# A change to a kernel

A Trainium2 kernel in raw Bass. Each change is traced through the code before it is run; then its result is given, and at the end why.

## The inputs

From the reference program:

~~~python
D_MODEL = 1024
BATCH = 1
SEQ = 1024
DEPTH = 2
DEC_BATCH = 8
DEC_SEQ = 4
PAST_LEN = 2048
PAGE_SIZE = 128
D_MIX = D_MODEL
H_A = 4
W_A = (3 * D_MIX) // 8
DV_A = W_A // H_A
DK_A = DV_A // 2
CHUNK_A = 128
POOL_WINDOWS = (2, 4, 8, 16)
G_B = 4
W_B = D_MIX // 4
CG_B = W_B // G_B
POOL_HIST = 15
DH_C = 64
W_C = D_MIX - W_A - W_B
H_C = W_C // DH_C
Q_BLOCK = 128
D_FF = 4 * D_MODEL
EPS = 1e-6
FGATE_BIAS_C = 3.0
IN_SIZES = (H_A * DK_A, H_A * DK_A, W_A, H_A, H_A, W_A, W_B, W_C, W_C, W_C, H_C)
N_IN = H_A * DK_A * 2 + W_A * 2 + H_A * 2 + W_B + W_C * 3 + H_C
kernel_name = "hymba_mlstm_pool_fox_decode_step"
_drawn_inputs = setup_inputs
def setup_inputs(seed: int = 0) -> dict:
    key = jax.random.key(seed)
    ks = jax.random.split(key, 26)
    f32 = jnp.float32
    def nrm(k, shape, s):
        return jax.random.normal(k, shape, f32) * s
    n_pages = PAST_LEN // PAGE_SIZE
    n_phys = (5 * DEC_BATCH * n_pages + 3) // 4
    page_table = jax.random.permutation(ks[0], n_phys)[:DEC_BATCH * n_pages].reshape(DEC_BATCH, n_pages).astype(jnp.int32)
    off_fa = col_offset(4)
    off_fc = col_offset(10)
    gate_off = jnp.zeros((N_IN,), f32)
    gate_off = gate_off.at[off_fa:off_fa + H_A].set(jnp.linspace(3.0, 6.0, H_A))
    gate_off = gate_off.at[off_fc:off_fc + H_C].set(FGATE_BIAS_C)
    return {
        "x_prompt": nrm(ks[1], (BATCH, SEQ, D_MODEL), 1.0),
        "x_sample": nrm(ks[2], (DEC_BATCH, DEC_SEQ, D_MODEL), 1.0),
        "c_prompt": nrm(ks[3], (BATCH, D_MODEL), 1.0),
        "c_sample": nrm(ks[4], (DEC_BATCH, D_MODEL), 1.0),
        "cache_k": nrm(ks[5], (DEPTH, n_phys, PAGE_SIZE, H_C, DH_C), 1.0),
        "cache_v": nrm(ks[6], (DEPTH, n_phys, PAGE_SIZE, H_C, DH_C), 1.0),
        "cache_logf": jax.nn.log_sigmoid(nrm(ks[7], (DEPTH, n_phys, PAGE_SIZE, H_C), 1.0) + FGATE_BIAS_C),
        "page_table": page_table,
        "state_C": nrm(ks[8], (DEPTH, DEC_BATCH, H_A, DV_A, DK_A), 0.1),
        "state_n": nrm(ks[9], (DEPTH, DEC_BATCH, H_A, DK_A), 0.1),
        "state_m": nrm(ks[10], (DEPTH, DEC_BATCH, H_A), 0.5),
        "state_pool": nrm(ks[11], (DEPTH, DEC_BATCH, POOL_HIST, W_B), 1.0),
        "w_ada": nrm(ks[12], (DEPTH, D_MODEL, 6 * D_MODEL), 0.5 * D_MODEL ** -0.5),
        "b_ada": nrm(ks[13], (DEPTH, 6 * D_MODEL), 0.02),
        "g_norm1": 1.0 + nrm(ks[14], (DEPTH, D_MODEL), 0.05),
        "g_norm2": 1.0 + nrm(ks[15], (DEPTH, D_MODEL), 0.05),
        "w_in": nrm(ks[16], (DEPTH, D_MODEL, N_IN), D_MODEL ** -0.5),
        "b_in": nrm(ks[17], (DEPTH, N_IN), 0.02) + gate_off[None, :],
        "g_head_a": 1.0 + nrm(ks[18], (DEPTH, H_A, DV_A), 0.05),
        "w_pool": nrm(ks[19], (DEPTH, G_B, CG_B, CG_B), CG_B ** -0.5),
        "s_pool": 1.0 + nrm(ks[20], (DEPTH, W_B), 0.1),
        "w_out": nrm(ks[21], (DEPTH, D_MIX, D_MODEL), D_MIX ** -0.5),
        "w_up": nrm(ks[22], (DEPTH, D_MODEL, D_FF), D_MODEL ** -0.5),
        "w_down": nrm(ks[23], (DEPTH, D_FF, D_MODEL), D_FF ** -0.5),
        "g_final": 1.0 + nrm(ks[24], (D_MODEL,), 0.05),
    }
def setup_inputs(seed=0):
    import zlib
    import numpy as np
    out = dict(_drawn_inputs(seed))
    spreads = {}
    factors = {'cache_logf': 4.945, 'g_head_a': 8.0, 's_pool': 3.16}
    for name, (base, spread) in spreads.items():
        noise = np.random.default_rng([zlib.crc32(name.encode()), seed]).standard_normal(out[name].shape)
        drawn = base * np.exp(spread * noise) if base else spread * noise
        out[name] = __import__('jax').numpy.asarray(drawn.astype(out[name].dtype))
    for name, factor in factors.items():
        out[name] = (out[name] * factor).astype(out[name].dtype)
    return out
~~~

## The kernel

This version passes the check below. Parts that the changes do not touch are left out, as marked.

~~~python
import numpy as np
import concourse.bass as bass
from concourse import mybir
from concourse.alu_op_type import AluOpType as ALU
F32, F32R, I32 = mybir.dt.float32, mybir.dt.float32r, mybir.dt.int32
ACT = mybir.ActivationFunctionType
AXX = mybir.AxisListType.X
P = 128
LAYERS, DM, DFF = 2, 1024, 4096
SEQ, NB, NT = 1024, 8, 4
NS = NB * NT
TOK = SEQ + NS
NCH, CW = 3, TOK // 3
KT = DM // P
CH = SEQ // P
TT = CH + 1
HA, DK, DV = 4, 48, 96
HC, DH = 6, 64
# ... lines 19 to 21 left out
FF_GROUPS = DFF // DM
EPS = 1e-6
BIG = 1e30
QA, KA, VA, GT, OA, U, QC, KC, VC, NF = 0, 2, 4, 7, 8, 11, 13, 16, 19, 22
SH1, SC1, G1, SH2, SC2, G2 = range(0, 48, 8)
# ... lines 27 to 32 left out
CONST, NCONST = columns([("ident", P), ("tri", P), ("ones", P), ("head", HC * P), ("pair", 2 * P), ("rep", 32),
                         ("block", NS), ("later", NT), ("batch", NB), ("count", 2 * 16), ("width", 2),
                         ("scale", NF), ("eps", 1), ("fold", 9), ("pick", HC * NT), ("own", HC)])
PARAM, NPARAM = columns([("b_in", NF), ("b_ada", 48), ("g1", KT), ("g2", KT), ("head", 3), ("pool", 2),
                         ("wpool", 2 * P), ("m0", NB)])
def trunk(nc, xT, cT, consts, suffix, params, g_final, w_ada, w_in, w_out, w_ff, state, hist, kv, lfT, pages,
# ... lines 39 to 46 left out
    def tile(name, shape, offset, dt=F32):
        made[name] = made.get(name, 0) + 1
        assert made[name] == 1
        return nc.alloc_sbuf_tensor_at(name, shape, dt, offset=offset)
    ROW = TOK * 4
    con = tile("con", [P, NCONST], region(NCONST * 4))
    par = tile("par", [P, NPARAM], region(NPARAM * 4))
    mod = tile("mod", [P, 48, 9], region(48 * 9 * 4))
    cs = tile("cs", [P, KT, 9], region(KT * 9 * 4))
    gfin = tile("gfin", [P, KT], region(KT * 4))
    ptab = tile("ptab", [1, NB * PAGES], region(NB * PAGES * 4), I32)
    pcol = tile("pcol", [P, 1], region(4), I32)
    aH0, aL0 = region(KT * ROW), region(KT * ROW)
    F0 = region(NF * ROW)
    T0 = region(4 * ROW + 128)
    W0 = region(24576)
    assert T0 == F0 + NF * ROW
    aH = tile("aH", [P, KT, TOK], aH0, F32R)
    aL = tile("aL", [P, KT, TOK], aL0, F32R)
    F = tile("F", [P, NF, TOK], F0)
    x = tile("x", [P, KT, TOK], F0)
    hH = tile("hH", [P, KT, TOK], F0 + KT * ROW, F32R)
    hL = tile("hL", [P, KT, TOK], F0 + 2 * KT * ROW, F32R)
    raw = [tile(f"raw{s}", [P, KT, P], W0 + 4096 * s) for s in range(2)]
    whi = [tile(f"whi{s}", [P, KT, P], W0 + 4096 * (2 + s), F32R) for s in range(2)]
    wlo = [tile(f"wlo{s}", [P, KT, P], W0 + 4096 * (4 + s), F32R) for s in range(2)]
    wada = [tile(f"wada{s}", [P, KT, 256], W0 + 8192 * s) for s in range(3)]
    work = [tile(f"work{s}", [P, TOK], W0 + ROW * s) for s in range(5)]
    ev = [tile(f"ev{s}", [P, TOK], T0 + ROW * r) for s, r in enumerate((2, 3, 0))]
    res = tile("res", [P, NB, NT], T0 + 4 * ROW)
    PS = nc.alloc_psum_tensor("PS", [P, 8, 512], F32)
    sems = []
    def sem(name):
        s = nc.alloc_semaphore(name)
        sems.append(s)
        return s
    def c(name, rows=P):
        return con[0:rows, CONST[name]]
    def pr(name):
        return par[:, PARAM[name]]
    ident = con[:, CONST["ident"]]
    def three(ap):
        return ap.rearrange("p (c n) -> p c n", c=NCH)
    def banks(s):
        return PS[:, 3 * s:3 * s + 3, 0:CW]
    def per_token(ap):
        n = ap.shape[0]
        return ap.rearrange("p (b o) -> p b o", o=1).to_broadcast([n, NB, NT])
    def chain_on(eng, done, base=0):
        n = [0]
        def link(ins):
            n[0] += 1
# ... lines 99 to 104 stand in the diff
    i_g = [sem(f"start_gathered{l}") for l in range(LAYERS)]
    pages_n = lfT.shape[0] // LAYERS
    HP = HC * PG
# ... lines 108 to 111 left out
    with nc.Block() as block:
# ... lines 113 to 136 left out
        def _(pool):
            nc.gpsimd.memset(seg[:], 1.0).then_inc(i_seg, 1)
            nc.gpsimd.memset(none[:], 0.0).then_inc(i_seg, 1)
            pool.wait_ge(i_pg, 16)
            for l in range(LAYERS):
                pool.indirect_dma_start(out=Glf[l][:].rearrange("p h n -> p (h n)"), out_offset=None, in_=lfT,
                                        in_offset=bass.IndirectOffsetOnAxis(ap=pcol[:], axis=0),
                                        element_offset=l * pages_n * HP).then_inc(i_g[l], 16)
        @block.scalar
# ... lines 146 to 151 stand in the diff
            for l in range(LAYERS):
                pe.wait_ge(i_scan, l + 1)
                nc.tensor.matmul(PS[:, l, 0:HC], suf[:], Glf[l][:, :, PG - 1], start=True, stop=True).then_inc(i_off, 1)
        @block.vector
        def _(dve):
# ... lines 157 to 159 left out
            for l in range(LAYERS):
                dve.wait_ge(i_g[l], 16)
                g = Glf[l][:].rearrange("p h n -> p (h n)")
                nc.vector.tensor_tensor_scan(g, seg[:].rearrange("p h n -> p (h n)"), g, 0.0, ALU.mult, ALU.add).then_inc(i_scan, 1)
            for l in range(LAYERS):
                dve.wait_ge(i_off, l + 1)
                o = PS[:, l, 0:HC].rearrange("p (h o) -> p h o", o=1).to_broadcast([P, HC, PG])
                nc.vector.tensor_tensor(Glf[l][:], Glf[l][:], o, ALU.add).then_inc(i_sum, 1)
# ... lines 168 to 173 stand in the diff
        loaded = [sem(f"ada_loaded{s}") for s in range(3)]
        done, taken, folded, moved, lp = sem("ada_done"), sem("ada_taken"), sem("ada_folded"), sem("ada_moved"), sem("ada_params")
        padded = sem("ada_padded")
        N = 24
        with nc.Block() as block:
            @block.sync
            def _(sp):
                sp.dma_start(par[:], params[bass.ds(l, 1)].rearrange("a p n -> (a p) n")).then_inc(lp, 16)
                for i in range(N):
                    if i >= 3:
                        sp.wait_ge(done, i - 2)
                    sp.dma_start(wada[i % 3][:], w_ada[bass.ds(l * N + i, 1)].rearrange("a p k n -> (a p) k n")).then_inc(loaded[i % 3], 16)
            @block.tensor
            def _(pe):
                def rows(i):
# ... lines 189 to 211 left out
            def _(act):
                for i in range(N):
                    act.wait_ge(done, i + 1)
                    if i >= 2:
                        act.wait_ge(folded, i - 1)
                    nc.scalar.activation(mrow[i % 2][:], PS[:, i % 2, 0:256], ACT.Copy).then_inc(taken, 1)
            @block.vector
            def _(dve):
# ... lines 220 to 229 left out
                dve.wait_ge(moved, N)
                for sc, g in ((SC1, "g1"), (SC2, "g2")):
                    m = mod[:, sc:sc + KT, :]
# ... lines 233 to 329 stand in the diff
                last = nc.tensor.matmul(PS[:, 3 * p + n, 0:CW], w[:, k, :], a[:, k, n * CW:(n + 1) * CW],
# ... lines 331 to 375 stand in the diff
    cols = tile("cols", [P, TT, 3, HA], small0)
    CT = tile("CT", [P, HA, 97], small0 + 448)
# ... lines 378 to 384 left out
    E = [tile(f"E{s}", [P, 4 * P], T0 + 3 * ROW + 2048 * s) for s in range(2)]
    R3, Brow, arow, Mrow, mtrow = work
# ... lines 387 to 393 stand in the diff
        tr, bc, qdone = sem("rows_transposed"), sem("rows_broadcast"), sem("rows_q")
        sam = lambda t, r=HA: t[0:r, SEQ:TOK].rearrange("p (b t) -> p b t", b=NB)
        pro = lambda t, r=HA: t[0:r, 0:SEQ].rearrange("p (b t) -> p b t", b=CH)
        Z = F[:, GT, :]
        with nc.Block() as block:
            @block.sync
            def _(sp):
                sp.dma_start(C0[:], state[bass.ds(l, 1)].rearrange("a p b n -> (a p) b n")).then_inc(st, 16)
                sp.dma_start(o_k[bass.ds(l, 1)].rearrange("a p b n -> (a p) b n"), F[:, KC:KC + 3, :]).then_inc(st, 16)
                sp.dma_start(o_v[bass.ds(l, 1)].rearrange("a p b n -> (a p) b n"), F[:, VC:VC + 3, :]).then_inc(st, 16)
# ... lines 404 to 410 left out
            def _(pool):
                nc.gpsimd.memset(R3[:], 0.0).then_inc(zeroed, 1)
                nc.gpsimd.memset(cols[:], 1.0).then_inc(zeroed, 1)
                nc.gpsimd.memset(vA[:], 1.0).then_inc(zeroed, 1)
                nc.gpsimd.memset(qB[:], 0.0).then_inc(zeroed, 1)
                nc.gpsimd.memset(num[:], 0.0).then_inc(zeroed, 1)
                nc.gpsimd.memset(CT[:], 0.0).then_inc(zeroed, 1)
                for z in qz:
                    nc.gpsimd.memset(z[:], 0.0).then_inc(zeroed, 1)
# ... lines 420 to 547 left out
                        last = nc.tensor.matmul(PS[0:n, MB[u % 2], h * P:h * P + n], con[0:HA, CONST["head"]][:, h * P:h * P + n],
                                                Mrow[0:HA, t0:t0 + n], start=True, stop=True)
# ... lines 550 to 613 left out
            def _(pool):
                for u, (ch, n) in enumerate(units):
                    pool.wait_ge(S["exp"], u + 1)
                    v_ = E[u % 2][0:n, :].rearrange("p (h t) -> p h t", h=HA)[:, :, 0:n]
                    nc.gpsimd.affine_select(out=v_, in_=v_, compare_op=ALU.is_ge, fill=0.0, base=0,
                                            pattern=[[0, HA], [1, n]], channel_multiplier=-1).then_inc(S["masked"], 1)
# ... lines 620 to 667 left out
            def _(sp):
                sp.wait_ge(S["state"], CH)
                for e in range(2):
                    sp.dma_start(o_C[bass.ds(l, 1), 64 * e:64 * e + 64].rearrange("a p b n -> (a p) b n"),
                                 CT[64 * e:64 * e + 64].rearrange("p (b e) n -> p b e n", e=2)[:, :, e]).then_inc(st, 16)
                sp.wait_ge(S["state"], CH + 1)
                sp.dma_start(o_Cs[bass.ds(l, 1)].rearrange("a p b n -> (a p) b n"), C0[:]).then_inc(st, 16)
                sp.wait_ge(st, 48)
    def mlstm_out(l):
        chain, squared, rooted, ready, turned, joined = (sem(f"heads_{n}") for n in ("chain", "sum", "root", "ready", "turned", "joined"))
# ... lines 678 to 681 left out
        with nc.Block() as block:
            @block.vector
            def _(dve):
                link = chain_on(dve, chain)
                den = nv[:, :, DV]
                link(nc.vector.scalar_tensor_tensor(s0, den, -1.0, den, ALU.mult, ALU.max))
# ... lines 688 to 694 stand in the diff
                link(nc.vector.reciprocal(s1, s2))
                nc.vector.tensor_tensor(sv, nv[:, :, 0:DV], wide(s1), ALU.mult).then_inc(ready, 1)
# ... lines 697 to 705 left out
            def _(act):
                act.wait_ge(squared, 1)
                nc.scalar.activation(s2, s0, ACT.Sqrt, scale=1.0 / DV, bias=c("eps")).then_inc(rooted, 1)
            @block.tensor
            def _(pe):
                pe.wait_ge(ready, 1)
                for t in range(TT):
                    n = min(P, TOK - t * P)
                    if t >= 4:
# ... lines 715 to 721 stand in the diff
    ext = tile("ext", [P, 2, NB, HIST + NT], W0 + 3 * ROW)
    e2 = [tile(f"e{i}", [P, NB, HIST + NT], W0 + 3 * ROW + 1280 + 640 * i) for i in range(4)]
    tail = tile("tail", [P, 2, HIST], W0 + 3 * ROW + 1280 + 4 * 640)
    def pooling(l):
        ld, chain, ready, prod, moved, st = (sem(f"pool_{n}") for n in ("loaded", "chain", "ready", "product", "moved", "store"))
        with nc.Block() as block:
            @block.sync
            def _(sp):
                with nc.allow_non_contiguous_dma(reason="rows of 15"):
                    for j in range(2):
                        sp.dma_start(ext[:, j, :, 0:HIST], hist[bass.ds(l, 1), :, j].rearrange("a p b n -> (a p) b n")).then_inc(ld, 16)
# ... lines 733 to 775 left out
            def _(pe):
                for j in range(2):
                    pe.wait_ge(prod, j + 1)
                    for n in range(NCH):
                        last = nc.tensor.matmul(PS[:, 3 * j + n, 0:CW], par[:, PARAM["wpool"]][:, j * P:(j + 1) * P],
                                                ubar[:, j, n * CW:(n + 1) * CW], start=True, stop=True)
                    last.then_inc(moved, 1)
            @block.scalar
            def _(act):
                for j in range(2):
                    act.wait_ge(moved, j + 1)
                    nc.scalar.activation(three(F[:, U + j, :]), banks(j), ACT.Identity, scale=par[:, PARAM["pool"]][:, j:j + 1])
    MIX = (OA, OA + 1, OA + 2, U, U + 1, QC, QC + 1, QC + 2)
# ... lines 789 to 810 left out
    low = tile("low", [P, 2 * NB], G0 + 1152)
# ... lines 812 to 862 left out
    def attention(l):
# ... lines 864 to 877 left out
        with nc.Block() as block:
# ... lines 879 to 938 left out
                            nc.tensor.matmul(PS[:, bank[key], :], con[0:HC, CONST["head"]][:, (2 * j + e) * P:(2 * j + e + 1) * P],
                                             F[0:HC, GT, half * 512:(half + 1) * 512], start=True, stop=True).then_inc(S["filled"], 1)
# ... lines 941 to 1144 left out
                nc.vector.tensor_tensor(four(share[:]), four(share[:]), wide, ALU.mult).then_inc(S["weights"], 1)
# ... lines 1146 to 1155 left out
            def _(act):
# ... lines 1157 to 1164 left out
                def exps(i):
                    n = (units[i][1] + 1) * P
                    for e in range(2):
                        act.wait_ge(S["low"], 2 * i + e + 1)
                        nc.scalar.activation(Trow[i % 2][e][:, 0:n], Trow[i % 2][e][:, 0:n], ACT.Exp, scale=-1.0,
                                             bias=lowest[:, i % 4, e:e + 1], accum_out=sums[:, i % 4, e:e + 1]).then_inc(S["exp"], 1)
                def mixed(u):
# ... lines 1172 to 1189 left out
                for i in range(NU + 2):
# ... lines 1191 to 1199 left out
                    if b < NB and part == 0:
                        past_exp(b)
                    if b < NB and part == 1:
# ... lines 1203 to 1341 stand in the diff
                used = [s.num for s in sems[first:]]
# ... lines 1343 to 1349 stand in the diff
    L, i, o = a.shape
    return a.reshape(L, i // P, P, o // n_out, n_out).transpose(0, 3, 2, 1, 4)
# ... lines 1352 to 1366 left out
def constants():
    c = np.zeros((P, NCONST), np.float32)
    p, n = np.arange(P)[:, None], np.arange(P)[None]
# ... lines 1370 to 1375 stand in the diff
    for h in range(HA):
        at = CONST["pair"].start + (h // 2) * P + 64 * (h % 2)
# ... lines 1378 to 1399 left out
def kernel(**a):
# ... lines 1401 to 1403 left out
    L = LAYERS
    rows = np.concatenate([a["x_prompt"].reshape(SEQ, DM), a["x_sample"].reshape(NS, DM)])
    idx = input_columns()
    w_in = np.zeros((L, DM, NF * P), np.float32)
    w_in[:, :, idx >= 0] = a["w_in"][:, :, idx[idx >= 0]]
    b_in = np.zeros((L, NF * P), np.float32)
# ... lines 1410 to 1419 left out
    up = tiles_of(a["w_up"], P).reshape(L, FF_GROUPS, KT, P, KT, P)
    down = a["w_down"].reshape(L, FF_GROUPS, KT, P, KT, P).transpose(0, 1, 4, 3, 2, 5)
    w_ff = np.stack([up, down], axis=2)
# ... lines 1423 to 1431 left out
        "w_in": tiles_of(w_in, P).reshape(L * NF, P, KT, P), "w_out": tiles_of(a["w_out"], P).reshape(L * KT, P, KT, P),
# ... lines 1433 to 1470 left out
~~~

## The check

Each version is built for the chip and then run in the instruction-level simulator with its race detector on. The run must end, and the outputs must be finite and agree with the reference within bounds. A version can fail by a data race, a semaphore race, a deadlock, NaN or inf, wrong values, a read of memory that it has not written, or a refusal by the build. The simulator fills memory that was never written with NaN and refuses most reads of bytes that still belong to an earlier tile.

## Change 1, to the kernel above

~~~diff
--- before.py
+++ after.py
@@ -99,6 +99,32 @@
             ins.then_inc(done, 1)
             eng.wait_ge(done, base + n[0])
         return link
+    sq = [tile(f"square{s}", [P, TOK], a) for s, a in enumerate((T0 + ROW, F0 + 21 * ROW))]
+    sq_last = [tile(f"square_last{s}", [P, TOK], aH0 + ROW * s) for s in range(2)]
+    ss_mid = tile("squares_mid", [P, TOK], T0)
+    ss = tile("squares", [P, TOK], aL0 + 7 * ROW)
+    NQ = SEQ // 4
+    rr = tile("roots", [P, NQ + NS], F0 + 20 * ROW)
+    few = tile("few", [P, KT, NS], F0 + 20 * ROW + 2048)
+    plain = [tile(f"plain{s}", [P, SEQ], F0 + (8 + s) * ROW) for s in range(4)]
+    POOL_K = (2, 5)
+    SUMS = ("squared", "added")
+    ROOTS = ("summed", "rooted", "inverted", "spread")
+    HALVES = ("chain", "few", "scaled", "modded", "high", "low_dve", "low_pool")
+    def norm(name, parts):
+        return {n: sem(f"{name}_{n}") for n in parts}
+    def square(act, N, j, total, parts):
+        if j >= 3:
+            act.wait_ge(N["added"], j - 2)
+        nc.scalar.activation(total[:] if j == 0 else parts[j % 2][:], x[:, j, :], ACT.Square).then_inc(N["squared"], 1)
+    def add_square(dve, N, j, total, parts):
+        if j == 0:
+            return
+        dve.wait_ge(N["squared"], j + 1)
+        if j >= 2:
+            dve.wait_ge(N["added"], j - 1)
+        nc.vector.tensor_tensor(total[:], total[:], parts[j % 2][:], ALU.add).then_inc(N["added"], 1)
+    i_norm = norm("start", SUMS)
     i_in, i_sig, i_cs = sem("start_loaded"), sem("start_sigmoid"), sem("start_silu")
     i_pg, i_seg, i_scan, i_off, i_sum, i_out = (sem(f"start_{n}") for n in ("pages", "segments", "scanned", "offsets", "sums", "sums_out"))
     i_suf = sem("start_suffix")
@@ -146,6 +172,8 @@
         def _(act):
             act.wait_ge(i_in, 80)
             nc.scalar.activation(work[0][:, 0:KT * 9], cs[:].rearrange("p a b -> p (a b)"), ACT.Sigmoid).then_inc(i_sig, 1)
+            for j in range(KT):
+                square(act, i_norm, j, ss, ev)
         @block.tensor
         def _(pe):
             pe.wait_ge(i_suf, 16)
@@ -168,6 +196,8 @@
             dve.wait_ge(i_sig, 1)
             flat = cs[:].rearrange("p a b -> p (a b)")
             nc.vector.tensor_tensor(flat, flat, work[0][:, 0:KT * 9], ALU.mult).then_inc(i_cs, 1)
+            for j in range(KT):
+                add_square(dve, i_norm, j, ss, ev)
     mrow = [tile(f"mrow{s}", [P, 256], T0 + 1024 * s) for s in range(2)]
     cw = tile("cw", [P, KT, 32], T0 + 2048)
     def modulation(l):
@@ -233,97 +263,76 @@
                     b = pr(g).rearrange("p (a o) -> p a o", o=1).to_broadcast([P, KT, 9])
                     nc.vector.scalar_tensor_tensor(m, m, 1.0, b, ALU.add, ALU.mult).then_inc(moved, 1)
                 dve.wait_ge(moved, N + 2)
-    def rms(name, block, out):
-        squared, summed, rooted = sem(f"{name}_squared"), sem(f"{name}_summed"), sem(f"{name}_rooted")
-        def act_part(act):
-            for k in range(KT):
-                if k >= 2:
-                    act.wait_ge(summed, k - 1)
-                nc.scalar.activation(ev[k % 2][:], x[:, k, :], ACT.Square).then_inc(squared, 1)
-            act.wait_ge(summed, KT)
-            nc.scalar.activation(three(out), banks(0), ACT.Sqrt, bias=c("eps")).then_inc(rooted, 1)
-        def pe_part(pe):
-            for k in range(KT):
-                pe.wait_ge(squared, k + 1)
-                for n in range(NCH):
-                    last = nc.tensor.matmul(PS[:, n, 0:CW], c("ones"), ev[k % 2][:, n * CW:(n + 1) * CW],
-                                            start=k == 0, stop=k == KT - 1)
-                last.then_inc(summed, 1)
-        return act_part, pe_part, rooted
-    def normalise(l, name, sc, sh, spill):
-        chain, scaled, modded, high = (sem(f"{name}_{n}") for n in ("chain", "scaled", "modded", "high"))
-        spilled, low = sem(f"{name}_spilled"), sem(f"{name}_low")
-        rs = ev[2]
-        with nc.Block() as block:
-            act_rms, pe_rms, rooted = rms(name, block, rs[:])
-            if spill:
-                @block.sync
-                def _(sp):
-                    sp.dma_start(x_spill, x[:]).then_inc(spilled, 16)
-                    sp.wait_ge(spilled, 16)
-            @block.tensor
-            def _(pe):
-                pe_rms(pe)
-            @block.scalar
-            def _(act):
-                act_rms(act)
-                for k in range(KT):
-                    t = work[k % 4]
-                    act.wait_ge(scaled, k + 1)
-                    nc.scalar.activation(t[:, 0:SEQ], t[:, 0:SEQ], ACT.Identity, scale=mod[:, sc + k, 0:1],
-                                         bias=mod[:, sh + k, 0:1]).then_inc(modded, 1)
-            @block.gpsimd
-            def _(pool):
-                for k in range(KT):
-                    pool.wait_ge(modded, k + 1)
-                    nc.gpsimd.tensor_copy(aH[:, k, :], work[k % 4][:]).then_inc(high, 1)
-            @block.vector
-            def _(dve):
-                link = chain_on(dve, chain)
-                dve.wait_ge(rooted, 1)
-                link(nc.vector.reciprocal(rs[:], rs[:]))
-                def take_low(k):
-                    dve.wait_ge(high, k + 1)
-                    nc.vector.tensor_tensor(aL[:, k, :], work[k % 4][:], aH[:, k, :].bitcast(F32), ALU.subtract).then_inc(low, 1)
-                for k in range(KT):
-                    t = work[k % 4]
-                    if k >= 4:
-                        dve.wait_ge(low, k - 3)
-                    link(nc.vector.tensor_tensor(t[:], x[:, k, :], rs[:], ALU.mult))
-                    s = t[:, SEQ:TOK].rearrange("p (b t) -> p b t", b=NB)
-                    link(nc.vector.tensor_tensor(s, s, per_token(mod[:, sc + k, 1:9]), ALU.mult))
-                    nc.vector.tensor_tensor(s, s, per_token(mod[:, sh + k, 1:9]), ALU.add).then_inc(scaled, 1)
-                    if k >= 1:
-                        take_low(k - 1)
-                take_low(KT - 1)
-    def stream(name, l, weights, n_panels):
-        s = {"loaded": [sem(f"{name}_loaded{i}") for i in range(2)]}
-        for n in ("high", "split", "done", "room", "chain", "chain_in"):
-            s[n] = sem(f"{name}_{n}")
-        def sync_part(sp):
-            def load(i, p):
-                sp.dma_start(raw[p][:], weights[bass.ds(l * n_panels + 2 * i + p, 1)].rearrange("a p k n -> (a p) k n"))\
-                    .then_inc(s["loaded"][p], 16)
-            for p in range(2):
-                load(0, p)
-            with sp.Fori(1, n_panels // 2) as i:
-                for p in range(2):
-                    sp.wait_ge(s["split"], 2 * i + p - 1)
-                    load(i, p)
-        def pool_part(pool):
-            def split(i, p):
-                pool.wait_ge(s["loaded"][p], 16 * i + 16)
-                pool.sem_inc(s["chain_in"], 1)
-                nc.gpsimd.tensor_copy(whi[p][:], raw[p][:]).then_inc(s["high"], 1)
-                pool.wait_ge(s["high"], 2 * i + p + 1)
-                nc.gpsimd.tensor_tensor(wlo[p][:], raw[p][:], whi[p][:].bitcast(F32), ALU.subtract).then_inc(s["split"], 1)
-            for p in range(2):
-                split(0, p)
-            with pool.Fori(1, n_panels // 2) as i:
-                for p in range(2):
-                    pool.wait_ge(s["done"], 2 * i + p - 1)
-                    split(i, p)
-        return s, sync_part, pool_part
+    def sum_squares(pe, N, total):
+        for g in range(4):
+            nc.tensor.matmul(PS[32 * g:32 * g + 32, 7, 0:NQ], c("ones")[:, 0:32], total[:, NQ * g:NQ * (g + 1)], start=True, stop=True)
+        for g in range(4):
+            last = nc.tensor.matmul(PS[32 * g:32 * g + 32, 7, NQ:NQ + NS], c("ones")[:, 0:32], total[:, SEQ:TOK], start=True, stop=True)
+        last.then_inc(N["summed"], 1)
+    def spread_roots(pe, N):
+        pe.wait_ge(N["inverted"], 1)
+        for g in range(4):
+            r = slice(32 * g, 32 * g + 32)
+            nc.tensor.matmul(PS[:, 3 + g, 0:NQ], con[r, CONST["head"]][:, 0:P], rr[r, 0:NQ], start=True, stop=True)
+        nc.tensor.matmul(PS[:, 3, NQ:NQ + NS], con[0:32, CONST["head"]][:, 0:P], rr[0:32, NQ:NQ + NS], start=True, stop=True).then_inc(N["spread"], 1)
+    def root(act, N):
+        act.wait_ge(N["summed"], 1)
+        nc.scalar.activation(rr[:], PS[:, 7, 0:NQ + NS], ACT.Sqrt, bias=c("eps")).then_inc(N["rooted"], 1)
+    def invert(dve, N):
+        dve.wait_ge(N["rooted"], 1)
+        nc.vector.reciprocal(rr[:], rr[:]).then_inc(N["inverted"], 1)
+        dve.wait_ge(N["spread"], 1)
+    def modulate(act, N, sc, sh):
+        def round_high(k):
+            act.wait_ge(N["modded"], k + 1)
+            nc.scalar.activation(aH[:, k, 0:SEQ], plain[k % 4][:], ACT.Copy).then_inc(N["high"], 1)
+        for k in range(KT):
+            t = plain[k % 4]
+            act.wait_ge(N["scaled"], k + 1)
+            nc.scalar.activation(t[:], t[:], ACT.Identity, scale=mod[:, sc + k, 0:1], bias=mod[:, sh + k, 0:1]).then_inc(N["modded"], 1)
+            if k:
+                round_high(k - 1)
+        round_high(KT - 1)
+    def lower_half(eng, ops, N, k, name):
+        eng.wait_ge(N["high"], k + 1)
+        ops.tensor_tensor(aL[:, k, 0:SEQ], plain[k % 4][:], aH[:, k, 0:SEQ].bitcast(F32), ALU.subtract).then_inc(N[name], 1)
+    def wait_low(eng, N, k):
+        before = sum(i in POOL_K for i in range(k + 1))
+        eng.wait_ge(N["low_pool" if k in POOL_K else "low_dve"], before if k in POOL_K else k + 1 - before)
+    def scale_rows(dve, N, sc, sh):
+        link = chain_on(dve, N["chain"])
+        f4 = few[:].rearrange("p k (b t) -> p k b t", b=NB)
+        token = lambda first: mod[:, first:first + KT, 1:9].rearrange("p k (b o) -> p k b o", o=1).to_broadcast([P, KT, NB, NT])
+        rs_ = PS[:, 3, NQ:NQ + NS].rearrange("p (o n) -> p o n", o=1).to_broadcast([P, KT, NS])
+        link(nc.vector.tensor_tensor(few[:], x[:, :, SEQ:TOK], rs_, ALU.mult))
+        link(nc.vector.tensor_tensor(f4, f4, token(sc), ALU.mult))
+        link(nc.vector.tensor_tensor(f4, f4, token(sh), ALU.add))
+        link(nc.vector.tensor_copy(aH[:, :, SEQ:TOK], few[:]))
+        nc.vector.tensor_tensor(aL[:, :, SEQ:TOK], few[:], aH[:, :, SEQ:TOK].bitcast(F32), ALU.subtract).then_inc(N["few"], 1)
+        for k in range(KT):
+            if k >= 4:
+                wait_low(dve, N, k - 4)
+            nc.vector.tensor_tensor(plain[k % 4][:].rearrange("p (g n) -> p g n", g=4), x[:, k, 0:SEQ].rearrange("p (g n) -> p g n", g=4),
+                                    PS[:, 3:7, 0:NQ], ALU.mult).then_inc(N["scaled"], 1)
+            if k and k - 1 not in POOL_K:
+                lower_half(dve, nc.vector, N, k - 1, "low_dve")
+        lower_half(dve, nc.vector, N, KT - 1, "low_dve")
+    def stream(name, source):
+        loaded = [sem(f"{name}_loaded{i}") for i in range(2)]
+        s = {n: sem(f"{name}_{n}") for n in ("high", "split", "done", "room", "used")}
+        def load(sp, n):
+            if n >= 2:
+                sp.wait_ge(s["split"], n - 1)
+            sp.dma_start(raw[n % 2][:], source(n).rearrange("a p k n -> (a p) k n")).then_inc(loaded[n % 2], 16)
+        def split(pool, n):
+            p = n % 2
+            pool.wait_ge(loaded[p], 16 * (n // 2 + 1))
+            if n >= 2:
+                pool.wait_ge(s["done"], n - 1)
+            nc.gpsimd.tensor_copy(whi[p][:], raw[p][:]).then_inc(s["high"], 1)
+            pool.wait_ge(s["high"], n + 1)
+            nc.gpsimd.tensor_tensor(wlo[p][:], raw[p][:], whi[p][:].bitcast(F32), ALU.subtract).then_inc(s["split"], 1)
+        return s, load, split
     def tile_product(p, k, high, low):
         for w, a in ((whi[p], high), (whi[p], low), (wlo[p], high)):
             for n in range(NCH):
@@ -331,45 +340,77 @@
                                         start=k == 0 and w is whi[p] and a is high,
                                         stop=k == KT - 1 and w is wlo[p])
         return last
-    def panel_product(p, high, low):
+    def panel(pe, s, n, high, low, tile_ready=None):
+        pe.wait_ge(s["split"], n + 1)
+        if n >= 2:
+            pe.wait_ge(s["room"], n - 1)
         for k in range(KT):
-            last = tile_product(p, k, high, low)
-        return last
-    def add_residual(link, t, gate, j, last_sem):
-        link(nc.vector.scalar_tensor_tensor(x[:, bass.ds(j, 1), 0:SEQ].rearrange("p a n -> p (a n)"), t[:, 0:SEQ],
-                                            mod[:, bass.ds(gate + j, 1), 0:1].rearrange("p a n -> p (a n)"),
-                                            x[:, bass.ds(j, 1), 0:SEQ].rearrange("p a n -> p (a n)"), ALU.mult, ALU.add))
-        g = mod[:, bass.ds(gate + j, 1), 1:9].rearrange("p a n -> p (a n)")
-        link(nc.vector.tensor_tensor(res[:], t[:, SEQ:TOK].rearrange("p (b t) -> p b t", b=NB), per_token(g), ALU.mult))
-        xs = x[:, bass.ds(j, 1), SEQ:TOK].rearrange("p a (b t) -> p (a b) t", b=NB)
-        nc.vector.tensor_tensor(xs, xs, res[:], ALU.add).then_inc(last_sem, 1)
+            if tile_ready:
+                tile_ready(k)
+            last = tile_product(n % 2, k, high, low)
+        last.then_inc(s["done"], 1)
+    def gated(act, s, n, gate):
+        p = n % 2
+        act.wait_ge(s["done"], n + 1)
+        if n >= 2:
+            act.wait_ge(s["used"], n - 1)
+        rest = SEQ - 2 * CW
+        nc.scalar.activation(ev[p][:, 0:2 * CW].rearrange("p (c n) -> p c n", c=2), PS[:, 3 * p:3 * p + 2, 0:CW], ACT.Identity, scale=mod[:, gate, 0:1])
+        nc.scalar.activation(ev[p][:, 2 * CW:SEQ], PS[:, 3 * p + 2, 0:rest], ACT.Identity, scale=mod[:, gate, 0:1])
+        nc.scalar.activation(ev[p][:, SEQ:TOK], PS[:, 3 * p + 2, rest:CW], ACT.Copy).then_inc(s["room"], 1)
+    def add_residual(dve, link, s, n, gate, j):
+        t = ev[n % 2]
+        dve.wait_ge(s["room"], n + 1)
+        if n:
+            dve.wait_ge(s["used"], n)
+        link(nc.vector.tensor_tensor(res[:], t[:, SEQ:TOK].rearrange("p (b t) -> p b t", b=NB), per_token(mod[:, gate, 1:9]), ALU.mult))
+        xs = x[:, j, SEQ:TOK].rearrange("p (b t) -> p b t", b=NB)
+        nc.vector.tensor_tensor(xs, xs, res[:], ALU.add)
+        nc.vector.tensor_tensor(x[:, j, 0:SEQ], x[:, j, 0:SEQ], t[:, 0:SEQ], ALU.add).then_inc(s["used"], 1)
     def projection(l):
-        s, sync_part, pool_part = stream("in", l, w_in, NF)
-        biased = sem("in_biased")
+        s, load, split = stream("in", lambda n: w_in[bass.ds(l * NF + n, 1)])
+        N = norm("norm1", ROOTS + HALVES)
+        biased, spilled = sem("in_biased"), sem("in_spilled")
         with nc.Block() as block:
-            block.sync(sync_part)
-            block.gpsimd(pool_part)
+            @block.sync
+            def _(sp):
+                load(sp, 0)
+                load(sp, 1)
+                sp.dma_start(x_spill, x[:]).then_inc(spilled, 16)
+                for n in range(2, NF):
+                    load(sp, n)
+                sp.wait_ge(spilled, 16)
+            @block.gpsimd
+            def _(pool):
+                split(pool, 0)
+                split(pool, 1)
+                for k in POOL_K:
+                    lower_half(pool, nc.gpsimd, N, k, "low_pool")
+                for n in range(2, NF):
+                    split(pool, n)
             @block.tensor
             def _(pe):
-                with pe.Fori(0, NF // 2) as i:
-                    for p in range(2):
-                        pe.wait_ge(s["split"], 2 * i + p + 1)
-                        pe.wait_ge(s["room"], 2 * i + p + 1)
-                        panel_product(p, aH, aL).then_inc(s["done"], 1)
+                sum_squares(pe, N, ss)
+                spread_roots(pe, N)
+                pe.wait_ge(N["few"], 1)
+                panel(pe, s, 0, aH, aL, lambda k: wait_low(pe, N, k))
+                for n in range(1, NF):
+                    panel(pe, s, n, aH, aL)
             @block.vector
             def _(dve):
                 nc.vector.tensor_tensor(pr("b_in"), pr("b_in"), c("scale"), ALU.mult).then_inc(biased, 1)
+                invert(dve, N)
+                scale_rows(dve, N, SC1, SH1)
             @block.scalar
             def _(act):
-                act.sem_inc(s["room"], 2)
+                root(act, N)
+                modulate(act, N, SC1, SH1)
                 act.wait_ge(biased, 1)
-                with act.Fori(0, NF // 2) as i:
-                    for p in range(2):
-                        j = 2 * i + p
-                        act.wait_ge(s["done"], j + 1)
-                        nc.scalar.activation(F[:, bass.ds(j, 1), :].rearrange("p a (c n) -> p (a c) n", c=NCH), banks(p),
-                                             ACT.Identity, scale=con[:, bass.ds(CONST["scale"].start + j, 1)],
-                                             bias=par[:, bass.ds(PARAM["b_in"].start + j, 1)]).then_inc(s["room"], 1)
+                act.wait_ge(spilled, 16)
+                for n in range(NF):
+                    act.wait_ge(s["done"], n + 1)
+                    nc.scalar.activation(three(F[:, n, :]), banks(n % 2), ACT.Identity, scale=con[:, CONST["scale"].start + n:CONST["scale"].start + n + 1],
+                                         bias=par[:, PARAM["b_in"].start + n:PARAM["b_in"].start + n + 1]).then_inc(s["room"], 1)
     vA = tile("vA", [P, TT, HA, DV + 1], aH0)
     vC = tile("vC", [P, TT, HC * DH], aH0 + 13984)
     small0 = aH0 + 13984 + TT * HC * DH * 4
@@ -387,7 +428,7 @@
     num = tile("num", [P, TT, HA, 97], aL0 + 3 * ROW)
     C0 = tile("C0", [P, 2 * NB, 97], aL0 + 3 * ROW + 13984)
     wKb = tile("wKb", [P, NB, 2 * P], aL0)
-    sq = tile("sq", [P, TT, HA, DV], W0)
+    sqv = tile("sqv", [P, TT, HA, DV], W0)
     def rows_and_values(l):
         st, sc_, turned, moved, zeroed = (sem(f"rows_{n}") for n in ("store", "chain", "turned", "moved", "zeroed"))
         abs_done, stateful, exped, rowsdone = (sem(f"rows_{n}") for n in ("log", "state", "exp", "ready"))
@@ -688,7 +729,7 @@
                 link(nc.vector.tensor_tensor(th(s0), th(s0), cols[:, :, 2, :], ALU.max))
                 link(nc.vector.reciprocal(s1, s0))
                 link(nc.vector.tensor_tensor(nv[:, :, 0:DV], nv[:, :, 0:DV], wide(s1), ALU.mult))
-                sv = sq[:].rearrange("p t h v -> p (t h) v")
+                sv = sqv[:].rearrange("p t h v -> p (t h) v")
                 link(nc.vector.tensor_tensor(sv, nv[:, :, 0:DV], nv[:, :, 0:DV], ALU.mult))
                 nc.vector.tensor_reduce(s0, sv, axis=AXX, op=ALU.add).then_inc(squared, 1)
                 dve.wait_ge(rooted, 1)
@@ -715,7 +756,7 @@
                         pe.wait_ge(joined, t - 3)
                     for j in range(3):
                         last = nc.tensor.transpose(PS[:, t % 4, j * P:j * P + n],
-                                                   sq[0:n, t].rearrange("p h v -> p (h v)")[:, j * P:(j + 1) * P], ident[0:n, 0:n])
+                                                   sqv[0:n, t].rearrange("p h v -> p (h v)")[:, j * P:(j + 1) * P], ident[0:n, 0:n])
                     last.then_inc(turned, 1)
     w2, w4, w8 = work[0], work[1], work[2]
     ubar = tile("ubar", [P, 2, TOK], T0 + ROW)
@@ -1203,139 +1244,121 @@
                         past_turned(b)
                 act.wait_ge(S["gap"], 1)
                 nc.scalar.activation(share[:], share[:], ACT.Exp).then_inc(S["share"], 1)
-    def out_projection(l):
-        s, sync_part, pool_part = stream("out", l, w_out, KT)
-        reload, high, split, used = (sem(f"out_{n}") for n in ("x", "mix_high", "mix_split", "used"))
+    def out_and_mlp(l):
+        up = lambda g, j: KT + 2 * KT * g + j
+        down = lambda g, j: KT + 2 * KT * g + KT + j
+        NP = KT + 2 * KT * FF_GROUPS
+        s, load, split = stream("ff", lambda n: w_out[bass.ds(l * KT + n, 1)] if n < KT else w_ff[bass.ds(l * 2 * KT * FF_GROUPS + n - KT, 1)])
+        N, M = norm("norm2", SUMS + ROOTS + HALVES), norm("next", SUMS)
+        reload, high, mixed, chain = (sem(f"out_{n}") for n in ("x", "mix_high", "mix_split", "chain"))
+        last_group = FF_GROUPS - 1
         with nc.Block() as block:
             @block.sync
             def _(sp):
+                load(sp, 0)
+                load(sp, 1)
                 sp.dma_start(x[:], x_spill).then_inc(reload, 16)
-                sync_part(sp)
-            block.gpsimd(pool_part)
+                for n in range(2, NP):
+                    load(sp, n)
+            @block.gpsimd
+            def _(pool):
+                for n in range(NP):
+                    split(pool, n)
+                    if n == KT + 1:
+                        for k in POOL_K:
+                            lower_half(pool, nc.gpsimd, N, k, "low_pool")
             @block.tensor
             def _(pe):
-                pe.wait_ge(split, KT)
-                with pe.Fori(0, KT // 2) as i:
-                    for p in range(2):
-                        pe.wait_ge(s["split"], 2 * i + p + 1)
-                        pe.wait_ge(s["room"], 2 * i + p + 1)
-                        panel_product(p, aH, aL).then_inc(s["done"], 1)
+                panel(pe, s, 0, aH, aL, lambda k: pe.wait_ge(mixed, k + 1))
+                for n in range(1, KT):
+                    panel(pe, s, n, aH, aL)
+                pe.wait_ge(N["added"], KT - 1)
+                sum_squares(pe, N, ss_mid)
+                spread_roots(pe, N)
+                pe.wait_ge(N["few"], 1)
+                for g in range(FF_GROUPS):
+                    for j in range(KT):
+                        panel(pe, s, up(g, j), aH, aL, (lambda k: wait_low(pe, N, k)) if g == j == 0 else None)
+                    for j in range(KT):
+                        panel(pe, s, down(g, j), hH, hL, (lambda k: pe.wait_ge(s["used"], up(g, k) + 1)) if j == 0 else None)
             @block.scalar
             def _(act):
                 for k in range(KT):
                     nc.scalar.activation(aH[:, k, :], F[:, MIX[k], :], ACT.Copy).then_inc(high, 1)
-                act.sem_inc(s["room"], 2)
-                evacuate(act, s, used, [(KT // 2, 0, ACT.Copy)], None)
-            @block.vector
-            def _(dve):
-                for k in range(KT):
-                    dve.wait_ge(high, k + 1)
-                    nc.vector.tensor_tensor(aL[:, k, :], F[:, MIX[k], :], aH[:, k, :].bitcast(F32), ALU.subtract).then_inc(split, 1)
-                dve.sem_inc(used, 2)
-                dve.wait_ge(reload, 16)
-                with dve.Fori(0, KT // 2) as i:
-                    for p in range(2):
-                        dve.wait_ge(s["room"], 2 * i + p + 3)
-                        link = chain_on(dve, s["chain"], (2 * i + p) * 2)
-                        add_residual(link, ev[p], G1, 2 * i + p, used)
-    def evacuate(act, s, used, runs, g):
-        for pairs, first, func in runs:
-            with act.Fori(0, pairs) as i:
-                for p in range(2):
-                    j = (first + 2 * i + p) if g is None else (16 * g + first + 2 * i + p)
-                    act.wait_ge(s["done"], j + 1)
-                    act.wait_ge(used, j + 1)
-                    nc.scalar.activation(three(ev[p][:]), banks(p), func).then_inc(s["room"], 1)
-    def mlp(l):
-        s, sync_part, pool_part = stream("ff", l, w_ff, 2 * KT * FF_GROUPS)
-        used, hidden, c2 = (sem(f"ff_{n}") for n in ("used", "hidden", "hidden_chain"))
-        with nc.Block() as block:
-            block.sync(sync_part)
-            block.gpsimd(pool_part)
-            @block.tensor
-            def _(pe):
-                def panel(g, first, i, p, high, low):
-                    j = 16 * g + first + 2 * i + p
-                    pe.wait_ge(s["split"], j + 1)
-                    pe.wait_ge(s["room"], j + 1)
-                    panel_product(p, high, low).then_inc(s["done"], 1)
-                def down_as_hidden_comes(g):
-                    pe.wait_ge(s["split"], 16 * g + KT + 1)
-                    pe.wait_ge(s["room"], 16 * g + KT + 1)
-                    for k in range(KT):
-                        pe.wait_ge(hidden, KT * g + k + 1)
-                        last = tile_product(0, k, hH, hL)
-                    last.then_inc(s["done"], 1)
-                with pe.Fori(0, FF_GROUPS) as g:
-                    with pe.Fori(0, KT // 2) as i:
-                        for p in range(2):
-                            panel(g, 0, i, p, aH, aL)
-                    down_as_hidden_comes(g)
-                    panel(g, KT, 0, 1, hH, hL)
-                    with pe.Fori(1, KT // 2) as i:
-                        for p in range(2):
-                            panel(g, KT, i, p, hH, hL)
-            @block.scalar
-            def _(act):
-                act.sem_inc(s["room"], 2)
-                with act.Fori(0, FF_GROUPS) as g:
-                    evacuate(act, s, used, [(KT // 2, 0, ACT.Relu), (KT // 2, KT, ACT.Copy)], g)
-            @block.vector
-            def _(dve):
-                dve.sem_inc(used, 2)
-                with dve.Fori(0, FF_GROUPS) as g:
-                    with dve.Fori(0, KT // 2) as i:
-                        for p in range(2):
-                            j = 2 * i + p
-                            t = ev[p][:]
-                            dve.wait_ge(s["room"], 16 * g + j + 3)
-                            link = chain_on(dve, c2, (KT * g + j) * 2)
-                            link(nc.vector.tensor_tensor(t, t, t, ALU.mult))
-                            H = hH[:, bass.ds(j, 1), :].rearrange("p a n -> p (a n)")
-                            link(nc.vector.tensor_copy(H, t))
-                            nc.vector.tensor_tensor(hL[:, bass.ds(j, 1), :].rearrange("p a n -> p (a n)"), t, H.bitcast(F32), ALU.subtract)\
-                                .then_inc(hidden, 1)
-                            dve.wait_ge(hidden, KT * g + j + 1)
-                            dve.sem_inc(used, 1)
-                    with dve.Fori(0, KT // 2) as i:
-                        for p in range(2):
-                            j = 2 * i + p
-                            dve.wait_ge(s["room"], 16 * g + KT + j + 3)
-                            link = chain_on(dve, s["chain"], (KT * g + j) * 2)
-                            add_residual(link, ev[p], G2, j, used)
-    def final(l):
-        chain, scaled, stored, ready = (sem(f"final_{n}") for n in ("chain", "scaled", "stored", "ready"))
-        rs = ev[2]
-        with nc.Block() as block:
-            act_rms, pe_rms, rooted = rms("final", block, rs[:])
-            @block.tensor
-            def _(pe):
-                pe_rms(pe)
-            @block.scalar
-            def _(act):
-                act_rms(act)
+                for j in range(KT):
+                    gated(act, s, j, G1 + j)
+                    act.wait_ge(s["used"], j + 1)
+                    square(act, N, j, ss_mid, sq)
+                root(act, N)
+                modulate(act, N, SC2, SH2)
+                for g in range(FF_GROUPS):
+                    for j in range(KT):
+                        n = up(g, j)
+                        act.wait_ge(s["done"], n + 1)
+                        act.wait_ge(s["used"], n - 1)
+                        nc.scalar.activation(three(ev[n % 2][:]), banks(n % 2), ACT.Relu).then_inc(s["room"], 1)
+                    for j in range(KT):
+                        gated(act, s, down(g, j), G2 + j)
+                        if g == last_group:
+                            act.wait_ge(s["used"], down(g, j) + 1)
+                            square(act, M, j, ss, sq_last)
             @block.vector
             def _(dve):
                 link = chain_on(dve, chain)
-                dve.wait_ge(rooted, 1)
-                link(nc.vector.reciprocal(rs[:], rs[:]))
+                for k in range(KT):
+                    dve.wait_ge(high, k + 1)
+                    nc.vector.tensor_tensor(aL[:, k, :], F[:, MIX[k], :], aH[:, k, :].bitcast(F32), ALU.subtract).then_inc(mixed, 1)
+                dve.wait_ge(reload, 16)
+                for j in range(KT):
+                    add_residual(dve, link, s, j, G1 + j, j)
+                    add_square(dve, N, j, ss_mid, sq)
+                invert(dve, N)
+                scale_rows(dve, N, SC2, SH2)
+                for g in range(FF_GROUPS):
+                    for j in range(KT):
+                        n = up(g, j)
+                        t = ev[n % 2][:]
+                        dve.wait_ge(s["room"], n + 1)
+                        link(nc.vector.tensor_tensor(hH[:, j, :], t, t, ALU.mult))
+                        link(nc.vector.tensor_tensor(t, t, t, ALU.mult))
+                        nc.vector.tensor_tensor(hL[:, j, :], t, hH[:, j, :].bitcast(F32), ALU.subtract).then_inc(s["used"], 1)
+                    for j in range(KT):
+                        add_residual(dve, link, s, down(g, j), G2 + j, j)
+                        if g == last_group:
+                            add_square(dve, M, j, ss, sq_last)
+                dve.wait_ge(M["added"], KT - 1)
+    def final(l):
+        N = norm("final", ROOTS)
+        scaled, stored = sem("final_ready"), sem("final_stored")
+        with nc.Block() as block:
+            @block.tensor
+            def _(pe):
+                sum_squares(pe, N, ss)
+                spread_roots(pe, N)
+            @block.scalar
+            def _(act):
+                root(act, N)
+            @block.vector
+            def _(dve):
+                invert(dve, N)
                 for k in range(KT):
                     if k >= 4:
                         dve.wait_ge(stored, 16 * (k - 3))
-                    nc.vector.scalar_tensor_tensor(work[k % 4][:], x[:, k, :], gfin[:, k:k + 1], rs[:], ALU.mult, ALU.mult).then_inc(ready, 1)
+                    t = work[k % 4]
+                    nc.vector.scalar_tensor_tensor(t[:, SEQ:TOK], x[:, k, SEQ:TOK], gfin[:, k:k + 1], PS[:, 3, NQ:NQ + NS], ALU.mult, ALU.mult)
+                    nc.vector.scalar_tensor_tensor(t[:, 0:SEQ].rearrange("p (g n) -> p g n", g=4), x[:, k, 0:SEQ].rearrange("p (g n) -> p g n", g=4),
+                                                   gfin[:, k:k + 1], PS[:, 3:7, 0:NQ], ALU.mult, ALU.mult).then_inc(scaled, 1)
             @block.sync
             def _(sp):
                 for k in range(KT):
-                    sp.wait_ge(ready, k + 1)
+                    sp.wait_ge(scaled, k + 1)
                     sp.dma_start(y[:, k, :], work[k % 4][:]).then_inc(stored, 16)
-                    sp.wait_ge(stored, 16 * (k + 1))
+                sp.wait_ge(stored, 16 * KT)
     first = len(sems)
     with nc.Fori(0, RUN_LAYERS) as l:
         for stage in STAGES:
-            {"modulation": modulation, "norm1": lambda l: normalise(l, "norm1", SC1, SH1, True), "projection": projection,
-             "rows": rows_and_values, "mlstm": mlstm, "mlstm_out": mlstm_out, "pooling": pooling, "attention": attention,
-             "out": out_projection, "norm2": lambda l: normalise(l, "norm2", SC2, SH2, False),
-             "mlp": mlp}[stage](l)
+            {"modulation": modulation, "projection": projection, "rows": rows_and_values, "mlstm": mlstm, "mlstm_out": mlstm_out,
+             "pooling": pooling, "attention": attention, "out_and_mlp": out_and_mlp}[stage](l)
         with nc.Block() as block:
             @block.sync
             def _(sp):
@@ -1343,7 +1366,7 @@
                 sp.sem_clear(range(min(used), max(used) + 1))
     if FINAL:
         final(0)
-STAGES = ("modulation", "norm1", "projection", "rows", "mlstm", "mlstm_out", "pooling", "attention", "out", "norm2", "mlp")
+STAGES = ("modulation", "projection", "rows", "mlstm", "mlstm_out", "pooling", "attention", "out_and_mlp")
 FINAL = True
 RUN_LAYERS = LAYERS
 def tiles_of(a, n_out):
@@ -1370,6 +1393,7 @@
     c[:, CONST["ident"]] = p == n
     c[:, CONST["tri"]] = np.where(n > p, BIG, 0)
     c[:, CONST["ones"]] = 1.0 / DM
+    c[::32, CONST["head"].start:CONST["head"].start + P] = 1
     for h in range(HC):
         c[h, CONST["head"].start + h * P:CONST["head"].start + (h + 1) * P] = 1
         c[h, CONST["rep"].start + h * NT:CONST["rep"].start + (h + 1) * NT] = 1
~~~

### Trace

**Step 1. The diff in order.**
- Startup: new tiles `sq`, `sq_last`, `ss_mid`, `ss`, `rr`, `few`, `plain`; helpers `square` and `add_square`; semaphores `i_norm`. ACT squares `x` into `ss` and `ev`, and DVE adds.
- `rms` and `normalise` give way to `sum_squares` (bank 7), `spread_roots` (banks 3 to 6), `root`, `invert`, `modulate`, `lower_half`, `scale_rows`.
- `stream` is unrolled. `panel`, `gated` and `add_residual` use `split`, `done`, `room`, `used`.
- `projection` absorbs norm1 and the spill.
- Tile `sq` of the heads becomes `sqv`.
- `out_and_mlp` merges three stages over 72 panels.
- `final` uses the PSUM roots; its `stored` waits change.
- `STAGES` changes, and `constants` puts ones at rows 0, 32, 64, 96 of `head`'s first block.

**Step 2. Overlays.** ROW is 4224 bytes. `hL` spans F0+16 to F0+24 ROW, so `hL[4]` covers `rr` and `few`, `hL[5]` covers `sq[1]`, `hL[6]` covers `ss_mid`, and `hL[7]` covers `sq[0]`. `plain` is `hH[0..3]`. `rr` takes 1152 bytes, and `few` sits at 2048 to 3072, inside one row. Can DVE write `hH[0]` while Pool still reads `plain`? DVE waits `room` at 9, which follows panel 8, and panel 8 ran `wait_low` for every k. That closes it. `hL[6]` is written after `spread`, hence after PE read `ss_mid`.

**Step 3. Square sums.** ACT at j=0 writes `total`, at j=1 `parts[1]`, at j=2 `parts[0]`; at j=3 it waits `added` at 1, the add of j=1. DVE at j=1 waits `squared` at 2, and at j=7 waits 8 and `added` at 6. Seven increments end it, matching `KT - 1`. Whether the startup tiles in the lines left out share bytes with `ev` or `ss` is not shown.

`ss` is aL row 7. In the last group ACT writes it after `done` for down(3,0), when PE has finished every read of `aL`. `modulation`'s printed tiles do not touch it.

**Step 4. Roots in PSUM.** For g=0..3 the matmul writes partitions 32g to 32g+31 of bank 7, columns 0:256, with K=128 and M=32. The Trainium skill's TensorE page allows column tiles at 0/32/64/96. The second set writes columns 256:288 with `start=True`; the PSUM page says that clears bits and not data, and nothing accumulates there. All 288 columns in four quadrants are written before `root` reads them.

`spread_roots` takes row tiles 32g into separate banks 3+g, and the last matmul shares bank 3 only with row tile 0. Row 32g alone of each 32 rows is one in `head` block 0, so the product is rr's row 32g. Printed uses of `head` elsewhere read rows 0:HC or 0:HA, whose values do not change.

**Step 5. The halves.** DVE k=0 posts `scaled` 1. At k=1 it posts 2, then `lower_half(0)` waits `high` 1, and ACT gives that after its k=1 activation. At k=4 DVE waits `low_dve` 1. At k=6 `wait_low(2)` asks `low_pool` 1; Pool needs `high` 3, produced at ACT k=3. At k=7 `low_dve` 3 came from rows 0, 1, 3. The end is `lower_half(7)` with six DVE and two Pool halves. Pool does these after splits 0 and 1 in `projection`; in `out_and_mlp` after split 9, which needs only `done` 8. No cycle appears.

Do DVE reads of banks 3 to 6 meet PE? Panel 0 or 8 writes banks 0 to 2; panel 1 or 9 follows all the low halves, hence all eight DVE products.

`scale_rows` has one PSUM input per instruction, and its broadcast operands have three free dimensions.

**Step 6. Streams.** Load n waits `split` n-1, split n waits `done` n-1, panel n waits `room` n-1. At n=2 these are 1, 1, 1; at n=71 they are 70 each. `loaded[n % 2]` has one DMA in flight per semaphore, because load n follows the split of n-2. In `projection`, ACT waits `spilled` before writing `F`, and `done` 1 before covering `plain`.

**Step 7. Residuals.** `gated` splits 704, 320 and 32 columns, totalling 1056. `used` reaches n+1 after panel n in both up and down phases. ACT at n=8 needs 7, and at n=16 needs 15. `add_residual` waits `used` at n before rewriting `res`. `down(g,0)` waits `used` at `up(g,k)+1` before reading `hH[k]`. Overwriting `hH` in the next group follows `room`, hence all down panels. Each of these counters has one incrementing engine.

**Step 8. `final`.** The old sync loop ended each trip with `sp.wait_ge(stored, 16 * (k + 1))`, so one store was in flight at a time. The new loop has only
`sp.wait_ge(scaled, k + 1)` and `sp.dma_start(y[:, k, :], work[k % 4][:]).then_inc(stored, 16)`, with one wait for 128 after it.

DVE keeps `if k >= 4: dve.wait_ge(stored, 16 * (k - 3))`. Trips k=0..3 need no wait, so four stores may be in flight, all adding to `stored`. At k=4 DVE waits for 16 before overwriting `work[0]`. Does 16 mean that store 0 has read `work[0]`? Each store contributes up to sixteen separate increments from engines that finish independently. The DMA page warns of exactly this: with two DMAs in flight on one semaphore, a wait for the first can be filled by early completions of the second, and completion is not FIFO per issuing engine. Stores 1, 2 and 3 can therefore supply part of the 16 while store 0 is unfinished.

Does another line order it? Between the stores SP waits only on `scaled`, which DVE raises. DVE has no other wait on a store. Nothing closes it. At k=5, 32 can likewise be met by a mix of stores 0 to 4. The closing wait for 128 is the total and is sound.

The consequence would be a write of `work[0]` under store 0's read, but the ambiguous wait itself comes first.

**Step 9. Remaining checks.** Semaphore use falls slightly: the merged stages need 48 against 50 before, `final` 6 against 7, startup adds 2. `stored` is created after the layer loop, so no clear touches it. Operands in `final` are SBUF, a per-partition scalar and one PSUM input, all legal.

**Step 10. Weighing.** The new overlays, banks and counters close on printed lines. The one open place is `stored` in `final`: four stores share one semaphore while DVE waits on intermediate values, and the line that serialised them is gone. The forecast is a semaphore race at the wait for 16 at k=4. The residual doubt is whether the detector treats stores of one queue as ordered, along with the startup placements that are not shown.

Verdict before the run: it fails with a semaphore race (chance of passing: 12 in 100).

### Result

The version failed with a semaphore race.

~~~text
SemaphoreRace: DVE (I-16200) waits for semaphore $243 final_stored >= 16, which can be met by SP (I-16214) (incremented it to 16) and also by SP (I-16218) (incremented it to 48): on hardware the wait may pass after either.
~~~

## Trying a fix

Step 8 found this fault. In the message DVE's wait is `final_stored` >= 16, the one at k=4 in `final`. SP's I-16214 reached 16 and I-16218 reached 48, so different stores can satisfy it. A repair needs one semaphore per `work` slot, keeping stores overlapped.

~~~diff
--- before.py
+++ after.py
@@ -1330,5 +1330,5 @@
     def final(l):
         N = norm("final", ROOTS)
-        scaled, stored = sem("final_ready"), sem("final_stored")
+        scaled, stored = sem("final_ready"), [sem(f"final_stored{s}") for s in range(4)]
         with nc.Block() as block:
             @block.tensor
@@ -1344,5 +1344,5 @@
                 for k in range(KT):
                     if k >= 4:
-                        dve.wait_ge(stored, 16 * (k - 3))
+                        dve.wait_ge(stored[k % 4], 16 * (k // 4))
                     t = work[k % 4]
                     nc.vector.scalar_tensor_tensor(t[:, SEQ:TOK], x[:, k, SEQ:TOK], gfin[:, k:k + 1], PS[:, 3, NQ:NQ + NS], ALU.mult, ALU.mult)
@@ -1353,6 +1353,7 @@
                 for k in range(KT):
                     sp.wait_ge(scaled, k + 1)
-                    sp.dma_start(y[:, k, :], work[k % 4][:]).then_inc(stored, 16)
-                sp.wait_ge(stored, 16 * KT)
+                    sp.dma_start(y[:, k, :], work[k % 4][:]).then_inc(stored[k % 4], 16)
+                for s in range(4):
+                    sp.wait_ge(stored[s], 16 * (KT // 4))
     first = len(sems)
     with nc.Fori(0, RUN_LAYERS) as l:
~~~

Each slot semaphore takes two stores. Store k+4 is issued only after `scaled` k+5, which follows DVE's wait for 16 on that slot, so only store k can fill the wait. The closing waits ask 32, the total per slot. Three more semaphores are needed; counting up from $243 that likely ends at $246, below 256. Allocation beyond the printed lines and a fault that this one hid remain as doubts, both small. Chance of passing: 87 in 100.

The patched version passed the check.

The run confirms that giving each `work` slot its own semaphore removes the race at the wait in `final` and that the three added semaphores fit; it does not show the patched version on a chip. The patch cures the fault: up to four stores may still be outstanding, and DVE still waits only for the store that last used its slot. Nothing of the change is given up beyond the three semaphores.

## Why change 1 failed

The rule is in the Trainium skill's DMA page: completion is not FIFO per issuing engine, and two DMAs in flight on one semaphore can fill each other's count. The old kernel had the same DVE wait, and SP's per-trip wait, which the change dropped, protected it. By that page a chip could be harmed too: `y` could receive overwritten data (not run).

The trace in hindsight. Step 8 decided it, and the patched version bears it out. Step 9 is false in "the merged stages need 48 against 50 before": `projection` takes 20 and `out_and_mlp` 26, so 46 against 50; its 6 against 7 for `final` and 2 for startup hold. Step 5 is false in "its broadcast operands have three free dimensions": `token` has three, but `rs_` is `[P, KT, NS]`, two. Step 3 left the startup tiles in unprinted lines open; the patched version, which keeps the rest of the change, passed the check, so the check found no fault there or in the overlays and banks of steps 2 to 7.

To carry over. When a change removes a wait that kept one DMA in flight, look for every wait on an intermediate count of the same semaphore. Such a wait is sound only if each increment that it does not count is ordered after the wait or after the increments that it counts. One semaphore per buffer slot gives that here, because the next store on a slot is issued only after the wait for the store before it.
